# A change to a kernel

A Trainium2 kernel in Tile. Each change is traced through the code before it is run; then its result is given, and at the end why.

## The inputs

From the reference program:

~~~python
D_MODEL = 1024
BATCH = 1
SEQ = 256
DEPTH = 1
CHUNK = 64
N_HEADS_A = 4
HEAD_DIM_A = 64
WIDTH_A = N_HEADS_A * 2 * HEAD_DIM_A
Q_BLOCK = 128
N_HEADS_B = 8
HEAD_DIM_B = 64
WIDTH_B = N_HEADS_B * HEAD_DIM_B
N_PREV_CHUNKS = 8
REL_CLIP = 128
IN_COLS = 3 * WIDTH_A + 3 * WIDTH_B + 2 * D_MODEL
N_EXPERTS = 32
TOP_K = 4
D_FF = 1024
SWIGLU_ALPHA = 1.702
SWIGLU_LIMIT = 7.0
EXPERT_BLOCK = 128
DEEPNORM_ALPHA = (2 * DEPTH) ** 0.25
DEEPNORM_BETA = (8 * DEPTH) ** -0.25
LN_EPS = 1e-5
DEPTH_2 = 2
CONV_DIM = D_MODEL // 2
CONV_WIDTH = 3
HG_HEADS = 4
HG_DK = 128
HG_DV = (D_MODEL // 2) // HG_HEADS
HG_FDIM = HG_HEADS * HG_DK
HG_WIDTH = HG_HEADS * HG_DV
SB_HEADS = 16
SB_HEAD_DIM = D_MODEL // SB_HEADS
SB_WIDTH = SB_HEADS * SB_HEAD_DIM
D_FF_2 = 4 * D_MODEL
N_EVEN = (DEPTH_2 + 1) // 2
N_ODD = DEPTH_2 // 2
AB_IN = 3 * CONV_DIM + 2 * HG_FDIM + 2 * HG_WIDTH
AB_MIX = CONV_DIM + HG_WIDTH
EPS = 1e-6
_drawn_inputs = setup_inputs
def setup_inputs(seed=0):
    out = dict(first_inputs(seed))
    for name, value in second_inputs(seed + 1).items():
        if name != "x":
            out[name + "_2"] = value
    return out
def setup_inputs(seed=0):
    import zlib
    import numpy as np
    out = dict(_drawn_inputs(seed))
    spreads = {}
    factors = {'b_gate': 8.0,
     'lambda_q1': 24.707,
     'lambda_k1': 3.845,
     'lambda_q2': 4.682,
     'lambda_k2': 6.963,
     'subln_w': 5.234,
     'rel_bias': 8.0,
     'w_branch_b': 2.9,
     'b_router': 8.0,
     'b_exp_in': 8.0,
     'b_exp_out': 8.0,
     'norm_mix_2': 4.687,
     'norm_mlp_2': 23.16,
     'hg_norm_2': 64.0,
     'lb_logits_2': 7.597,
     'q_norm_2': 200.0,
     'k_norm_2': 200.0,
     'w_qkv_2': 8.0,
     'w_out_c_2': 8.0}
    for name, (base, spread) in spreads.items():
        noise = np.random.default_rng([zlib.crc32(name.encode()), seed]).standard_normal(out[name].shape)
        drawn = base * np.exp(spread * noise) if base else spread * noise
        out[name] = __import__('jax').numpy.asarray(drawn.astype(out[name].dtype))
    for name, factor in factors.items():
        out[name] = (out[name] * factor).astype(out[name].dtype)
    return out
~~~

## The kernel

This version passes the check below. Parts that the changes do not touch are left out, as marked.

~~~python
import math
from contextlib import ExitStack
import concourse.bass as bass
import concourse.tile as tile
from concourse import mybir
from concourse.bass import ds
from concourse._compat import with_exitstack
F32 = mybir.dt.float32
F32R = mybir.dt.float32r
I32 = mybir.dt.int32
U32 = mybir.dt.uint32
AF = mybir.ActivationFunctionType
ALU = mybir.AluOpType
AX = mybir.AxisListType
ET = mybir.EngineType
NE = 32
CAP = 64
ALPHA = 2.0 ** 0.25
LAM_INIT = 0.8 - 0.6 * math.exp(0.0)
NEG = -1.0e30
class Fill:
    def __init__(self):
        self.q = []
        self.rate = 1.0
        self.due = 0.0
    def add(self, g):
        self.q.append(g)
    def tick(self):
        self.due += self.rate
        while self.due >= 1.0:
            self.due -= 1.0
            self.one()
    def one(self):
        while self.q:
            try:
                next(self.q[0])
                return True
            except StopIteration:
                self.q.pop(0)
        return False
    def drain(self):
        while self.one():
            pass
        self.due = 0.0
class Spare:
    def __init__(self, first, second):
        self.first, self.second = first, second
    def __getitem__(self, key):
        _, r, c = key
        if r == 0:
            return self.first[:, c]
        q = c.start // 1024
        return self.second[q][:, c.start - 1024 * q:c.stop - 1024 * q]
# ... lines 54 to 60 left out
):
    nc = tc.nc
    V, S, G, T = nc.vector, nc.scalar, nc.gpsimd, nc.tensor
    PSUM = bass.MemoryType.PSUM
    const = ctx.enter_context(tc.tile_pool(name="const", bufs=1))
    act = ctx.enter_context(tc.tile_pool(name="act", bufs=1))
    ring = ctx.enter_context(tc.tile_pool(name="ring", bufs=3))
    wsp = ctx.enter_context(tc.tile_pool(name="wsp", bufs=2))
    t2 = ctx.enter_context(tc.tile_pool(name="t2", bufs=8))
    accp = ctx.enter_context(tc.tile_pool(name="accp", bufs=5))
    sm = ctx.enter_context(tc.tile_pool(name="sm", bufs=10))
    pp = ctx.enter_context(tc.tile_pool(name="pp", bufs=4, space=PSUM))
    dram = ctx.enter_context(tc.tile_pool(name="dram", bufs=1, space=bass.MemoryType.DRAM))
    def bank(name="bank", tag="b"):
        return pp.tile([128, 512], F32, tag=tag, name=name)
    def tmp(name, n=512, dt=F32):
        return t2.tile([128, 512], dt, tag="t", name=name)[:, :n]
    def small(name, n=32):
        return sm.tile([128, 64], F32, tag="m", name=name)[:, :n]
    def bc_rows(src, n):
        return bass.AP(tensor=src.tensor, offset=src.offset, ap=[[0, 128], [1, n]])
    def rows_of(src, n, w=128):
        return bass.AP(tensor=src.tensor, offset=src.offset, ap=[[w, n], [1, w]])
# ... lines 84 to 87 left out
    x_tm = act.tile([128, 2, 1024], F32, name="x_tm")
    h1 = act.tile([128, 2, 1024], F32, name="h1")
    bcs = act.tile([128, 2, 1024], F32, name="bcs")
# ... lines 91 to 94 left out
    ident = const.tile([128, 128], F32, name="ident")
# ... lines 96 to 98 left out
    def wload(src, shape_str, pool=None, parts=1, pin=False, **kw):
        s = (pool or ring).tile([128, 4096], F32, tag="w", name="w")
        n = 1
        for d in src.shape[1:]:
            n *= d
        view = s[:, 0:n].rearrange(shape_str, **kw)
        k = src.shape[1] // parts
        for i in range(parts):
            ins = nc.sync.dma_start(view[:, i * k:(i + 1) * k], src[:, i * k:(i + 1) * k])
            mark["SP"] = ins.ins
            if pin:
                keep(ins)
        return view
    def wcols(w, c0, ncol, k0=0, kc=8, pool=None, parts=1, pin=False):
        return wload(w[k0 * 128:(k0 + kc) * 128, c0:c0 + ncol].rearrange("(k p) n -> p k n", p=128),
                     "p (k n) -> p k n", k=kc, pool=pool, parts=parts, pin=pin)
# ... lines 115 to 119 left out
    raw1, raw2, rb = [accp.tile([128, 512], F32, tag="a", name=n) for n in ("raw1", "raw2", "rb")]
# ... lines 121 to 135 left out
    zero = const.tile([128, 1], F32, name="zero")
    V.memset(zero, 0.0)
    mhalf = const.tile([128, 1], F32, name="mhalf")
    V.memset(mhalf, -0.5)
    def rsqrt(dst, src, eps, scale=1.0):
        n = dst.shape[1]
        v, y, u = small("rsq_v", n), small("rsq_y", n), small("rsq_u", n)
        V.tensor_scalar(v, src, scale, eps, op0=ALU.mult, op1=ALU.add)
        V.tensor_scalar(u.bitcast(I32), v.bitcast(I32), 1, None, op0=ALU.arith_shift_right)
        V.tensor_scalar(y.bitcast(I32), u.bitcast(I32), -1.0, 1597463007.0, op0=ALU.mult, op1=ALU.add)
        for i in range(3):
            V.tensor_tensor(u, y, y, op=ALU.mult)
            V.scalar_tensor_tensor(u, v, -0.5, u, op0=ALU.mult, op1=ALU.mult)
            V.scalar_tensor_tensor(dst if i == 2 else y, u, 1.5, y, op0=ALU.add, op1=ALU.mult)
    def rsqrt_g(dst, src, eps, scale=1.0):
        n = dst.shape[1]
        v = small("rsq_v", n)
        V.tensor_scalar(v, src, scale, eps, op0=ALU.mult, op1=ALU.add)
        mark["G"] = G.tensor_tensor(dst, v, mhalf.to_broadcast([128, n]), op=ALU.pow).ins
    def stats(src, t, mv, name):
        st = small(name + "st", 12).rearrange("p (a k) -> p a k", a=2)
        for a in range(2):
            V.bn_stats(st[:, a, :], src[:, a * 512:(a + 1) * 512])
        return V.bn_aggr(mv[:, t, :], st).ins
    def split(hi, lo, src):
        mark["S"] = S.copy(hi, src).ins
        mark["V"] = V.tensor_tensor(lo, src, hi.bitcast(F32), op=ALU.subtract).ins
        return mark["V"]
    def two(a, c):
        return a[:, c:c + 2, :].rearrange("p a t -> p (a t)")
    def fm(src, evac, name, c0=0, n=8, tag="b"):
        for c in range(c0, c0 + n, 2):
            p = bank(name, tag)
            for t in range(2):
                for cc in range(2):
                    T.transpose(p[:, cc * 256 + t * 128:cc * 256 + (t + 1) * 128], src(t, c + cc), ident)
            last = evac(c, p)
            if c == c0:
                mark["first"] = last
        return last
    def evac_affine(xh, xl, g, b, keep=None):
        def f(c, p):
            v = tmp("aff") if keep is None else two(keep, c)
            S.activation(v[:, 0:256], p[:, 0:256], AF.Identity, bias=b[:, c:c + 1], scale=g[:, c:c + 1])
            V.tensor_scalar(v[:, 256:512], p[:, 256:512], g[:, c + 1:c + 2], b[:, c + 1:c + 2],
                            op0=ALU.mult, op1=ALU.add)
            if xh is not None:
                return split(two(xh, c), two(xl, c), v)
        return f
    hold, ready, deferred = [], [], []
    def wsplit(ws, k, n0):
        if ready:
            return ready.pop(0)
        wh = wsp.tile([128, 2, 512], F32R, tag="wh", name="wh")
        wl = wsp.tile([128, 2, 512], F32R, tag="wl", name="wl")
        with ExitStack() as held:
            for ins in hold.pop(0) if hold else ():
                held.enter_context(tc.issue_after(ins))
            split(wh, wl, ws[:, k:k + 2, n0:n0 + 512])
        return wh, wl
    def gemm_a(xh, xl, wk, outs, first=True, last=True):
        n = len(wk)
        for i in range(0, n, 2):
            ws, k, n0, _ = wk[i]
# ... lines 200 to 229 left out
    def whole(ws, n0=0, ks=range(8)):
        return [(ws, k, n0, k) for k in ks]
    def gemm_wide(ah, al, tiles, outs, side=iter(()), done=lambda n, t: None, cut=False):
        for i, (ws, c) in enumerate(tiles):
            if i == len(tiles) - 1:
                gemm_tail(ah, al, ws, c, outs, first=i == 0, done=done, cut=cut)
                return
            for n in range(2):
                gemm_a(ah, al, [(ws, k, 512 * n, c + k) for k in range(4)], outs[n], first=i == 0, last=False)
            next(side, None)
            fill.drain()
    def pieces(n, t, split=True):
        return [slice(0, 256), slice(256, 512)] if split and n == 1 and t == 1 else [slice(0, 512)]
# ... lines 243 to 262 left out
    def banks(name):
        return [bank(name, "g") for _ in range(2)]
    st1 = ExitStack()
    st2 = ExitStack()
    ring2 = st2.enter_context(tc.tile_pool(name="ring2", bufs=4, reuse_waits="tile"))
    ring3 = st2.enter_context(tc.tile_pool(name="ring3", bufs=1, reuse_waits="tile"))
    p1 = st1.enter_context(tc.tile_pool(name="p1", bufs=1))
    bias_b0 = p1.tile([128, 5, 256], F32, name="bias")
    xhl = ring2.tile([128, 2, 8, 256], F32R, tag="w", name="xhl")
    ohl = ring2.tile([128, 2, 2, 4, 256], F32R, tag="w", name="ohl")
    qk = ring2.tile([128, 4096], F32, tag="w", name="qk")
    vab = ring2.tile([128, 4096], F32, tag="w", name="vab")
    wa_t1 = ring3.tile([128, 2, 4, 512], F32, tag="w", name="wa")
# ... lines 276 to 278 left out
    def bias_b(h):
        return bias_b0[:, h] if h < 5 else bias_b1[:, h - 5]
# ... lines 281 to 292 left out
    vT0 = const.tile([128, 16], F32, name="vT0")
# ... lines 294 to 299 left out
    def spread(*srcs, eng=nc.sync):
        for i, v in enumerate(srcs):
            n = 2048 // len(srcs)
            eng.dma_start(bflat[:, i * n:(i + 1) * n], bc_rows(v, n))
    slot_i = const.tile([128, 64], F32, name="slot_i")
    G.iota(slot_i, pattern=[[1, 64]], base=0, channel_multiplier=0, allow_small_or_imprecise_dtypes=True)
    def qk_block(ws, i):
        o = banks("qkp")
        end = gemm_b(xh, xl, ws, 0, o)
        for m in range(2):
            dst = two(qkT[:, i], 2 * m)
            if i % 2 == 0:
                moved = S.activation(dst, o[m], AF.Copy, scale=0.125)
            else:
                moved = S.copy(dst, o[m])
        return end, moved.ins
    def v_block(ws, dst):
        o = banks("vp")
        gemm_a(xh, xl, whole(ws), o)
        for t in range(2):
            S.copy(dst[:, t], o[t])
# ... lines 321 to 323 left out
    with tc.issue_after(first_end):
        vT = const.tile([128, 128], F32, name="vT")
# ... lines 326 to 328 left out
        abT = const.tile([128, 96], F32, name="abT")
# ... lines 330 to 333 left out
    with tc.issue_after(after_v):
# ... lines 335 to 337 left out
        extd = dram.tile([8, 384], F32, name="extd")
# ... lines 339 to 342 left out
    with tc.issue_after(after_v), tc.issue_after(after_s):
        u_lt = const.tile([128, 128], F32, name="u_lt")
        V.tensor_scalar(u_lt, jp[:, 0:128], 0.0, None, op0=ALU.is_gt)
        ones = const.tile([128, 128], F32, name="ones")
# ... lines 347 to 351 left out
    with tc.issue_after(after_v), tc.issue_after(first_move):
        lam = const.tile([128, 1], F32, name="lam")
# ... lines 354 to 359 left out
        sub8 = const.tile([128, 1], F32, name="sub8")
        V.tensor_scalar(sub8, vT[:, 100:101], 1.0 - LAM_INIT, None, op0=ALU.mult)
    rtoe = h1.rearrange("p t n -> p (t n)").rearrange("p (h k) -> p h k", h=8)
    def softmax_pair(s, ps, bias_aps, nk, l, slope=1.0):
        for c in range(2):
            V.scalar_tensor_tensor(s[:, c, :nk], bias_aps[c], slope, ps[c][:, :nk], op0=ALU.mult, op1=ALU.add)
        m = small("smx", 2)
        V.tensor_reduce(m, s[:, :, :nk], axis=AX.X, op=ALU.max)
        nm_ = small("nm", 2)
        V.tensor_scalar(nm_, m, -1.0, None, op0=ALU.mult)
        for c in range(2):
            S.activation(s[:, c, :nk], s[:, c, :nk], AF.Exp, bias=nm_[:, c:c + 1], accum_out=l[:, c:c + 1])
    def scores(a, h, t):
        nk = 128 * (t + 1)
        ps = []
        for c in range(2):
            p = bank("sc")
            T.matmul(p[:, :nk], qkT[64 * c:64 * c + 64, a, h, t * 128:(t + 1) * 128],
                     qkT[64 * c:64 * c + 64, a + 1, h, 0:nk], start=True, stop=True)
            ps.append(p)
        return nk, ps
    def chain_a():
        ss = [small("ss", 4) for _ in range(2)]
        units = [(t, h) for t in range(2) for h in range(4)]
        held = {}
# ... lines 385 to 397 left out
        def second(u):
            t, h = u
            s = held.pop(u)
            p = bank("aT")
            for kt in range(t + 1):
                T.transpose(p[:, kt * 128:(kt + 1) * 128], s[:, 0, kt * 128:(kt + 1) * 128], ident)
            aT = tmp("aT", 256)
            S.copy(aT[:, :128 * (t + 1)], p[:, :128 * (t + 1)])
            held[u] = s, aT
        def third(u):
            t, h = u
            s, aT = held.pop(u)
            o = bank("oa")
            for kt in range(t + 1):
                T.matmul(o[:, 0:128], aT[:, kt * 128:(kt + 1) * 128], vA[:, kt, h * 128:(h + 1) * 128],
                         start=kt == 0, stop=kt == t)
            V.tensor_copy(oA[:, t, h * 128:(h + 1) * 128], o[:, 0:128])
            S.activation(s[:, 1, 0:128], o[:, 0:128], AF.Square, accum_out=ss[t][:, h:h + 1])
        def fin(t):
            r4 = small("r4", 4)
            rsqrt(r4, ss[t], 1e-5, 1.0 / 128.0)
            o3 = oA[:, t].rearrange("p (h d) -> p h d", h=4)
            V.tensor_tensor(o3, o3, r4[:, :, None].to_broadcast([128, 4, 128]), op=ALU.mult)
            p = bank("oaT")
            for h in range(4):
                T.transpose(p[:, h * 128:(h + 1) * 128], oA[:, t, h * 128:(h + 1) * 128], ident)
            v = tmp("oaS")
            V.tensor_scalar(v, p, sub8, None, op0=ALU.mult)
            split(ohl[:, 0, 0, :, t * 128:(t + 1) * 128], ohl[:, 0, 1, :, t * 128:(t + 1) * 128],
                  v.rearrange("p (h q) -> p h q", h=4))
        for i in range(len(units) + 2):
            if i < len(units):
                first(units[i])
                yield
            if 0 < i <= len(units):
                second(units[i - 1])
            if i > 1:
# ... lines 435 to 440 left out
    def chain_b():
        pT, held = {}, {}
        def first(j, t):
            nk, ps = scores(2, j, t)
            s = tmp("sB").rearrange("p (c k) -> p c k", c=2)
            l, r = small("l", 2), small("r", 2)
            softmax_pair(s, ps, [bias_b(2 * j + c)[:, 256 - nk:256] for c in range(2)], nk, l)
            V.reciprocal(r, l)
            for c in range(2):
                V.tensor_scalar(s[:, c, :nk], s[:, c, :nk], r[:, c:c + 1], None, op0=ALU.mult)
            held[j, t] = s
# ... lines 452 to 464 left out
        def third(j, t):
            if t:
                o = bank("ob")
                for c in range(2):
                    h = 2 * j + c
                    T.matmul(o[64 * c:64 * c + 64, 0:256], vB[:, 0, h * 64:(h + 1) * 64], pT[j][c][:, 0, :],
                             start=True, stop=False)
                    T.matmul(o[64 * c:64 * c + 64, 128:256], vB[:, 1, h * 64:(h + 1) * 64], pT[j][c][:, 1, 128:256],
                             start=False, stop=True)
                split(ohl[:, 1, 0, j, :], ohl[:, 1, 1, j, :], o[:, 0:256])
        units = [(j, t) for j in range(4) for t in range(2)]
        for i in range(len(units) + 2):
            if i < len(units):
                first(*units[i])
                yield
            if 0 < i <= len(units):
                second(*units[i - 1])
            if i > 1:
                third(*units[i - 2])
            yield
    silu_c = const.tile([128, 8], F32, name="silu_c")
    qsel = const.tile([128, 1], F32, name="qsel")
    V.tensor_reduce(qsel, ident[:, 0:128:32], axis=AX.X, op=ALU.add)
    modT = [const.tile([128, 48], F32, name=f"modT{l}") for l in range(2)]
    scl = [const.tile([128, 2, 8], F32, name=f"scl{l}") for l in range(2)]
    def ada_pool(pool, kp=4):
        return [lambda i: pool.tile([128, kp, 512], F32, tag="wa", name="wa"), True, kp]
    ada_ring = [lambda i: wa_t1[:, i], True, 4]
    pending = []
    def ada(items, late=True):
        def finish(l, j, acc, tag):
            v, hf = divmod(j, 2)
            p = bank("ada", tag)
            c = 8 * v + 4 * hf
            for q in range(4):
                T.matmul(p[:, q:q + 1], acc[:, q * 128:(q + 1) * 128], qsel, start=q == 0, stop=q == 3,
                         skip_group_check=True)
            V.tensor_tensor(modT[l][:, c:c + 4], p[:, 0:4], abT[:, 48 * l + c:48 * l + c + 4], op=ALU.add)
            if v in (1, 4) and hf:
                i = v // 3
                V.scalar_tensor_tensor(scl[l][:, i, :], modT[l][:, 8 * v:8 * v + 8], 1.0,
                                       vT[:, 32 + 16 * i + 8 * l:40 + 16 * i + 8 * l], op0=ALU.add, op1=ALU.mult)
        def flush(h):
            if h[1] // 2 in (2, 5):
                pending.append(h)
            else:
                finish(*h)
        def load(l, j, i, pin=False):
            w = ada_ring[0](i)
            r = 128 * ada_ring[2]
            ins = nc.gpsimd.dma_start(w, ada_w_2[l, r * i:r * (i + 1), 512 * j:512 * (j + 1)]
                                      .rearrange("(k p) n -> p k n", p=128))
            if pin:
                keep(ins)
            return w
        held, got = [], None
        for n, (l, j, tag) in enumerate(items):
            if len(held) > 2:
                flush(held.pop(0))
            if late and n == len(items) - 1:
                while held:
                    flush(held.pop(0))
                yield
            if got is None:
                got = [load(l, j, i, True) for i in range(2)]
                yield
            kp = ada_ring[2]
            nxt = []
            pa = bank("adp", tag)
            for i in range(8 // kp):
                for r in range(kp):
                    k = kp * i + r
                    q = 32 * (k % 4)
                    T.matmul(pa[q:q + 32, :], silu_c[:, k:k + 1].to_broadcast([128, 32]), got[i][:, r, :],
                             start=k < 4, stop=k >= 4, skip_group_check=True)
                if i + 2 < 8 // kp:
                    got.append(load(l, j, i + 2))
                elif ada_ring[1] and n + 1 < len(items):
                    nxt.append(load(*items[n + 1][0:2], i + 2 - 8 // kp))
            acc = accp.tile([128, 512], F32, tag="a", name="adacc")
            S.copy(acc, pa)
            got = nxt or None
            held.append((l, j, acc, tag))
            yield
# ... lines 549 to 551 left out
    def finish_rows(last=False):
        if last:
            late_rows.extend(gate_row(*h) for h in drain(iter(())))
        while late_rows:
            late_rows.pop(0)()
    def gate_cols(j):
        return gate[:, j // 6, 512 * (j % 2):512 * (j % 2) + 512]
    def gate_row(l, j, acc, tag):
        p = bank("ada", tag)
        g = gate_cols(j)
        keep(T.matmul(p, qsel.to_broadcast([128, 128]), acc, start=True, stop=True))
        return lambda: V.tensor_tensor(g, g, p, op=ALU.add)
    def drain_into(side):
        for _ in side:
            pass
    def drain(side):
        drain_into(side)
        taken = list(pending)
        pending.clear()
        return taken
# ... lines 572 to 596 left out
    rr = const.tile([128, 2, 32], F32, name="rr")
    gw = const.tile([128, 2, 32], F32, name="gw")
    cnt = const.tile([128, 32], F32, name="cnt")
    wr = const.tile([128, 8, 32], F32, name="wr")
    brt = const.tile([128, 32], F32, name="brt")
# ... lines 602 to 638 left out
    def evac_plain(c, p):
        split(two(xh, c), two(xl, c), p)
    fm(lambda t, c: mg[:, t, c * 128:(c + 1) * 128], evac_plain, "mT")
    wo = [wcols(w_out[0], 0, 1024, k0=4 * i, kc=4, pool=ring, pin=True) for i in range(2)]
    spread(ln1_g, ln1_b)
    o = [banks("wo") for _ in range(2)]
    def join(n, t):
        V.scalar_tensor_tensor(x_tm[:, t, 512 * n:512 * (n + 1)], x_tm[:, t, 512 * n:512 * (n + 1)], ALPHA, o[n][t],
                               op0=ALU.mult, op1=ALU.add)
# ... lines 648 to 650 left out
    i8 = const.tile([128, 2, 8], U32, name="i8")
    f8 = small("f8", 16).rearrange("p (t k) -> p t k", t=2)
    Mr = const.tile([128, 2, 32], F32R, name="M")
    M = Mr.bitcast(F32)
# ... lines 655 to 658 left out
    bi = accp.tile([128, 512], F32, tag="a", name="bi")
    keep(nc.sync.dma_start(bi, b_exp_in[0].rearrange("e (q n) -> (e q) n", q=4)))
    first_acc = [(bank("pg", "g"), bank("pu", "g")) for _ in range(2)]
    def expert_bias(p, oh, q, pin=lambda i: i, halves=(0, 1)):
        for hv in halves:
            pin(T.matmul(p[64 * hv:64 * hv + 64, :], oh[:, q + hv:q + hv + 1].to_broadcast([128, 64]), bi,
                         start=True, stop=False))
    def first_bias(e, i, halves=(0, 1)):
        expert_bias(first_acc[e][i], ident[:, 4 * e:4 * e + 4], 2 * i, keep, halves)
    pl = bank("lg")
    h1T = [tmp("h1T") for _ in range(4)]
    mv = small("ln1mv", 4).rearrange("p (t k) -> p t k", t=2)
    rs = small("ln1r", 2)
    for t in range(2):
        stats(x_tm[:, t], t, mv, "ln1")
        rsqrt_g(rs[:, t:t + 1], mv[:, t, 1:2], 1e-5)
        normed = V.tensor_scalar(x_tm[:, t], x_tm[:, t], mv[:, t, 0:1], rs[:, t:t + 1], op0=ALU.subtract, op1=ALU.mult).ins
    first_bias(0, 0)
    for t in range(2):
        for hf in range(2):
            p = bank("h1T")
            for c in range(4):
                keep(T.transpose(p[:, c * 128:(c + 1) * 128], x_tm[:, t, (4 * hf + c) * 128:(4 * hf + c + 1) * 128],
                                 ident))
            if hf:
                S.copy(h1T[2 * t + 1], p)
            else:
                V.tensor_copy(h1T[2 * t], p)
        if t == 0:
            with tc.issue_after(normed):
                V.tensor_tensor(h1[:, 0], x_tm[:, 0], bcs[:, 0], op=ALU.mult)
        for k in range(8):
            keep(T.matmul(pl[:, 32 * t:32 * t + 32], h1T[2 * t + k // 4][:, (k % 4) * 128:(k % 4 + 1) * 128], wr[:, k, :], start=k == 0,
                          stop=k == 7, skip_group_check=True))
        V.tensor_tensor(lg[:, t], pl[:, 32 * t:32 * t + 32], brt, op=ALU.add)
        V.max(m8[:, t], lg[:, t])
        V.max_index(i8[:, t], m8[:, t], lg[:, t])
        V.tensor_copy(f8[:, t], i8[:, t])
        V.tensor_scalar(Mr[:, t], slot_i[:, 0:32], f8[:, t, 0:1], None, op0=ALU.is_equal)
        for j in range(1, 4):
            V.scalar_tensor_tensor(Mr[:, t], slot_i[:, 0:32], f8[:, t, j:j + 1], M[:, t],
                                   op0=ALU.is_equal, op1=ALU.add)
    with tc.issue_after(mark["G"]):
        G.tensor_tensor(h1[:, 1], x_tm[:, 1], bcs[:, 0], op=ALU.mult)
        for t in (1, 0):
            G.tensor_tensor(h1[:, t], h1[:, t], bcs[:, 1], op=ALU.add)
    first_bias(0, 1)
    first_bias(1, 0)
    pr = bank("rank")
    keep(T.matmul(pr[:, 0:64], ur, Mr.rearrange("p t e -> p (t e)"), start=True, stop=False, skip_group_check=True))
    keep(T.matmul(pr[:, 32:64], onr, Mr[:, 0], start=False, stop=False, skip_group_check=True))
    keep(T.matmul(pr[:, 64:96], onr, Mr[:, 0], start=False, stop=False, skip_group_check=True))
    keep(T.matmul(pr[:, 64:96], onr, Mr[:, 1], start=False, stop=True, skip_group_check=True))
    V.scalar_tensor_tensor(rr, pr[:, 0:64].rearrange("p (t e) -> p t e", t=2), 1.0, M, op0=ALU.add, op1=ALU.mult)
    V.tensor_scalar(rr, rr, -1.0, None, op0=ALU.add)
    first_bias(1, 1)
    V.tensor_copy(cnt, pr[:, 64:96])
    st1.close()
    bo = []
    def load_bo():
        for n in range(2):
            bo.append(accp.tile([128, 512], F32, tag="a", name="bo")[0:32])
            nc.gpsimd.dma_start(bo[n], b_exp_out[0, :, 512 * n:512 * (n + 1)])
    n_tile = [0]
    def w_exp(e, only2=False):
        wi = w_exp_in[0, e] if isinstance(e, int) else w_exp_in[0, ds(e, 1)].rearrange("o k n -> (o k) n")
        wo_ = w_exp_out[0, e] if isinstance(e, int) else w_exp_out[0, ds(e, 1)].rearrange("o k n -> (o k) n")
        def pick():
            if only2:
                return ring2
            m = n_tile[0]
            n_tile[0] += 1
            return (ring2, ring, ring2, ring2, ring, ring3, ring, ring2)[m % 8] if m < 119 else (
                ring, ring, ring, ring2, ring2, ring3, ring2, ring2)[(m + 1) % 8]
        def tin(i):
            return wload(wi[i * 256:(i + 1) * 256, :].rearrange("(p r) n -> p r n", r=2), "p (r n) -> p r n", r=2,
                         pool=pick(), pin=not only2 and n_tile[0] <= 8,
                         parts=2 if isinstance(e, int) and e == NE - 1 and i > 1 else 1)
        def tout(i):
            return wload(wo_[i * 512:(i + 1) * 512, :].rearrange("(p r) n -> p r n", r=4), "p (r n) -> p r n", r=4,
                         pool=pick(), pin=not only2 and n_tile[0] <= 8,
                         parts=4 if isinstance(e, int) and e == NE - 1 and i == 1 else 1)
        def spare():
            src = wi[512:768, :].rearrange("(p r) n -> p r n", r=2)
            a = x_tm.rearrange("p t n -> p (t n)")
            b = [wsp.tile([128, 1024], F32, tag="wl", name="ws") for _ in range(2)]
            keep(nc.sync.dma_start(a, src[:, 0]))
            for q in range(2):
                keep(nc.sync.dma_start(b[q], src[:, 1, 1024 * q:1024 * (q + 1)]))
            return Spare(a, b)
        if isinstance(e, int) and e == 1:
            return [lambda: tin(0), lambda: tin(1), spare, lambda: tin(3)] + [lambda i=i: tout(i) for i in range(2)]
        return [lambda i=i: tin(i) for i in range(4)] + [lambda i=i: tout(i) for i in range(2)]
    def w_all(ld):
        w = [f() for f in ld]
        return w[0:4], w[4:6]
    def gather(rank_aps, pin=lambda i: i):
        n = len(rank_aps)
        xg = wsp.tile([128, 8, 128], F32, tag="wh", name="xg")
        sel = tmp("sel", 256).rearrange("p (t s) -> p t s", t=2)
        for t in range(2):
            for a in range(n):
                mark["sel"] = V.tensor_scalar(sel[:, t, a * 64:(a + 1) * 64], slot_i, rank_aps[a][:, t:t + 1], None,
                                              op0=ALU.is_equal).ins
        w = 64 * n
        for hf in range(2):
            p = bank("xg")
            for kc in range(4):
                i, r = divmod(4 * hf + kc, 2)
                for t in range(2):
                    pin(T.matmul(p[:, kc * 128:kc * 128 + w], h1[:, t, 256 * i + r:256 * (i + 1):2], sel[:, t, 0:w],
                                 start=t == 0, stop=t == 1))
            S.copy(xg[:, 4 * hf:4 * hf + 4, 0:w], p.rearrange("p (k s) -> p k s", k=4)[:, :, 0:w])
        return xg
    def spread_sel(rank_ap, gate_ap):
        sd = tmp("sd", 256).rearrange("p (t s) -> p t s", t=2)
        for t in range(2):
            for d_ in range(2):
                V.tensor_scalar(sd[:, t, d_ * 64:(d_ + 1) * 64], slot_i, rank_ap[:, t:t + 1], gate_ap[:, t:t + 1],
                                op0=ALU.is_equal, op1=ALU.mult)
        p2_ = bank("sT")
        for t in range(2):
            T.transpose(p2_[:, t * 128:(t + 1) * 128], sd[:, t], ident)
        sT = tmp("sTs", 256)
        S.copy(sT, p2_[:, 0:256])
        return sT
    def expert(xg, a, sel_, oh, tin, tout, mid=None, acc=None, sums=None, ahead=None):
        sT = sel_()
        pg_, pu_ = acc or (bank("pg", "g"), bank("pu", "g"))
        if acc is None:
            expert_bias(pg_, oh, 0)
            expert_bias(pu_, oh, 2)
        for i in range(4):
            for r, p, b0 in ((0, pg_, 0), (0, pu_, 1024), (1, pg_, 0), (1, pu_, 1024)) if i < 3 else (
                    (0, pg_, 0), (1, pg_, 0), (0, pu_, 1024), (1, pu_, 1024)):
                for hv in range(2):
                    up = T.matmul(p[64 * hv:64 * hv + 64, :], xg[:, 2 * i + r, a * 64:(a + 1) * 64],
                                  tin[i][:, r, b0 + hv * 512:b0 + (hv + 1) * 512], start=False, stop=i == 3 and r == 1)
            if i == 0:
                mark["up"] = up.ins
# ... lines 799 to 802 left out
        def take_sum(t, after):
            if sums is not None:
                with tc.issue_after(after):
                    for j in range(2):
                        p = bank("pc", "bg"[t])
                        T.matmul(p, ident, facc[:, t, j * 512:(j + 1) * 512], start=True, stop=False)
                        sums[t, j] = p
# ... lines 810 to 826 left out
        py = bank("py")
        for i in range(2):
            for r in range(4):
                for j in range(2):
                    T.matmul(py[64 * j:64 * j + 64, :], aT[:, r * 128 + i * 64:r * 128 + (i + 1) * 64],
                             tout[i][:, r, j * 512:(j + 1) * 512], start=i == 0 and r == 0, stop=i == 1 and r == 3)
        ys = tmp("ys")
        S.copy(ys, py)
        for t in range(2):
            pc = []
            for j in range(2):
                p = sums[t, j] if sums else bank("pc")
                T.matmul(p, sT[64 * j:64 * j + 64, t * 128:(t + 1) * 128], ys[64 * j:64 * j + 64, :],
                         start=not sums, stop=True)
                pc.append(p)
            for j in range(0 if sums else 2):
                f = facc[:, t, j * 512:(j + 1) * 512]
                V.tensor_tensor(f, f, pc[j], op=ALU.add)
    xg = gather([rr[:, :, 0]], keep)
    first_sel = mark["sel"]
    nm = small("nmx", 2)
# ... lines 848 to 858 left out
    def facc_init():
        next(ada0, None)
        with tc.issue_after(first_sel):
            for t in range(2):
                V.tensor_scalar(facc[:, t], h1[:, t], ALPHA, None, op0=ALU.mult)
    def ln2_rows():
        for i, v in enumerate((ln2_g, ln2_b)):
            for n in range(2):
                row = tmp("row")[0:1]
                nc.gpsimd.dma_start(row, rows_of(v[0:1, 512 * n:512 * (n + 1)], 1, 512))
                p = bank("row")
                T.matmul(p, ones[0:1, :], row, start=True, stop=True)
                S.copy(x_tm[:, i, 512 * n:512 * (n + 1)], p)
    def out_bias():
        pg = bank("gT")
        for t in range(2):
            T.transpose(pg[0:32, t * 128:(t + 1) * 128], gw[:, t], ident)
        gT = tmp("gTs", 256)
        V.tensor_copy(gT[0:32], pg[0:32, 0:256])
        for t in range(2):
            for n in range(2):
                p = bank("fi")
                T.matmul(p, gT[0:32, t * 128:(t + 1) * 128], bo[n], start=True, stop=True)
                f = facc[:, t, n * 512:(n + 1) * 512]
                V.tensor_tensor(f, f, p, op=ALU.add)
    tab = const.tile([128, 2, 16], F32, name="tab")
    ti = const.tile([128, 20], I32, name="ti")
    row_f = const.tile([128, 1], F32, name="row_f")
    lbl = const.tile([128, 2, 4], F32, name="lbl")
    late = ctx.enter_context(tc.tile_pool(name="late", bufs=1, side="right"))
    u_gt = late.tile([128, 128], F32R, name="u_gt")
    zmask = late.tile([128, 128], F32R, name="zmask")
    st_m = ExitStack()
    masks = st_m.enter_context(tc.tile_pool(name="mask", bufs=1, side="right")).tile([128, 5, 128], I32, name="masks")
    def later_consts():
        G.iota(row_f, pattern=[[1, 1]], base=0, channel_multiplier=1, allow_small_or_imprecise_dtypes=True)
        nb = small("nb", 32)
        V.tensor_scalar(nb, cnt, float(CAP), None, op0=ALU.is_gt)
        for m in (2, 3):
            V.scalar_tensor_tensor(nb, cnt, float(m * CAP), nb, op0=ALU.is_gt, op1=ALU.add)
        cum = small("cum", 32)
        V.tensor_tensor_scan(cum, ones[:, 0:32], nb, 0.0, op0=ALU.mult, op1=ALU.add)
        pre = small("pre", 32)
        V.tensor_tensor(pre, cum, nb, op=ALU.subtract)
        ia = tmp("ia").rearrange("p (j e) -> p j e", j=16)
        ib = tmp("ib").rearrange("p (j e) -> p j e", j=16)
        jb = slot_i[:, 0:16, None].to_broadcast([128, 16, 32])
        V.tensor_tensor(ia, jb, pre[:, None, :].to_broadcast([128, 16, 32]), op=ALU.is_ge)
        V.tensor_tensor(ib, jb, cum[:, None, :].to_broadcast([128, 16, 32]), op=ALU.is_lt)
        V.tensor_tensor(ia, ia, ib, op=ALU.mult)
        V.tensor_tensor(ib, ia, slot_i[:, None, 0:32].to_broadcast([128, 16, 32]), op=ALU.mult)
        V.tensor_reduce(tab[:, 0], ib, axis=AX.X, op=ALU.add)
        V.tensor_tensor(ib, ia, pre[:, None, :].to_broadcast([128, 16, 32]), op=ALU.mult)
        V.tensor_reduce(tab[:, 1], ib, axis=AX.X, op=ALU.add)
        V.tensor_tensor(tab[:, 1], slot_i[:, 0:16], tab[:, 1], op=ALU.subtract)
        V.tensor_scalar(tab[:, 1], tab[:, 1], 1.0, float(CAP), op0=ALU.add, op1=ALU.mult)
        V.tensor_copy(ti[:, 0:16], tab[:, 0])
        V.tensor_copy(ti[:, 16:17], cum[:, 31:32])
        jp2 = tmp("jp2", 128, I32)
        G.iota(jp2, pattern=[[1, 128]], base=0, channel_multiplier=-1)
        V.tensor_scalar(u_gt, jp2, 0.0, None, op0=ALU.is_lt)
        V.tensor_scalar(zmask, jp2, 0.0, NEG, op0=ALU.is_le, op1=ALU.mult)
        col = tmp("col", 128, I32)
        G.iota(col, pattern=[[1, 128]], base=0, channel_multiplier=0)
        row_i = small("row_i", 1).bitcast(I32)
        G.iota(row_i, pattern=[[1, 1]], base=0, channel_multiplier=1)
        for i, sh in enumerate((4, 3, 2, 1, 0)):
            ci, ri = tmp("ci", 128, I32), small("ri", 1).bitcast(I32)
            V.tensor_scalar(ci, col, sh, None, op0=ALU.arith_shift_right)
            V.tensor_scalar(ri, row_i, sh, None, op0=ALU.arith_shift_right)
            rf = small("rf", 1)
            V.tensor_copy(rf, ri)
            V.tensor_scalar(masks[:, i, :], ci, rf, None, op0=ALU.is_equal)
        for i in range(4):
            V.tensor_tensor(masks[:, i, :], masks[:, i, :], masks[:, i + 1, :], op=ALU.subtract)
            V.tensor_tensor(masks[:, i, :], masks[:, i, :], u_lt, op=ALU.mult)
        lb = small("lb", 12).rearrange("p (a c) -> p a c", a=3)
        lmx = small("lmx", 4)
        lt = vT[:, 88:100].rearrange("p (a c) -> p a c", a=3)
        V.tensor_tensor(lmx, lt[:, 0], lt[:, 1], op=ALU.max)
        V.tensor_tensor(lmx, lmx, lt[:, 2], op=ALU.max)
        V.tensor_tensor(lb, lt, lmx[:, None, :].to_broadcast([128, 3, 4]), op=ALU.subtract)
        S.activation(lb, lb, AF.Exp)
        lsum = small("lsum", 4)
        V.tensor_tensor(lsum, lb[:, 0], lb[:, 1], op=ALU.add)
        V.tensor_tensor(lsum, lsum, lb[:, 2], op=ALU.add)
        V.reciprocal(lsum, lsum)
        V.tensor_tensor(lbl[:, 0], lb[:, 0], lsum, op=ALU.mult)
        V.tensor_scalar(lbl[:, 1], lbl[:, 0], -1.0, 1.0, op0=ALU.mult, op1=ALU.add)
    sums, xg1 = {}, []
    def after_first():
        with tc.issue_after(mark["up"]):
            xg1.append(gather([rr[:, :, 1]]))
        facc_init()
    last_acc, last_sel = [], []
    def before_last():
        ee = NE - 1
        with tc.issue_after(mark["ups"]):
            last_acc.extend([bank("pg", "g"), bank("pu", "g")])
            for i in range(2):
                expert_bias(last_acc[i], ident[:, 4 * ee:4 * ee + 4], 2 * i)
            last_sel.append(spread_sel(rr[:, :, ee], gw[:, :, ee]))
    def pairs_of(e0, e1, xg, got=None):
        for e in range(e0, e1, 2):
            nxt = None
            for a in range(2):
                ee = e + a
                ld = w_exp(ee)
                if got is not None:
                    w = got + [f() for f in ld[3:]]
                    got = None
                    tin, tout = w[0:4], w[4:6]
                else:
                    tin, tout = w_all(ld)
                if ee == 1:
                    xg = xg1.pop()
                mid = {0: after_first, 2: load_bo, 4: ln2_rows, 6: out_bias}.get(ee)
                acc = first_acc[ee] if ee < 2 else last_acc if ee == NE - 1 else None
                expert(xg, a if e else 0, last_sel.pop if ee == NE - 1 else lambda: spread_sel(rr[:, :, ee], gw[:, :, ee]),
                       ident[:, 4 * ee:4 * ee + 4], tin, tout, mid, acc, sums if ee == NE - 1 else None,
                       before_last if ee == NE - 2 else None)
                if a == 0 and e + 2 < NE:
                    with tc.issue_after(mark["up"]):
                        nxt = gather([rr[:, :, e + 2 + b] for b in range(2)])
            xg = nxt
            if e == 0:
                later_consts()
        return xg
    xg = pairs_of(0, 20, xg)
    got = [f() for f in w_exp(20)[0:3]]
    with tc.issue_after(mark["SP"]):
        n_over = nc.values_load(ti[0:1, 16:17], min_val=0, max_val=15)
    with tc.For_i(0, n_over, 1) as it:
        eo = nc.values_load(ti[0:1, ds(it, 1)], engines=(ET.SP,), min_val=0, max_val=NE - 1)
        cur = small("cur", 2)
        V.tensor_copy(cur, tab[:, :, ds(it, 1)].rearrange("p a o -> p (a o)"))
        oh = small("oh", 32)
        V.tensor_scalar(oh, slot_i[:, 0:32], cur[:, 0:1], None, op0=ALU.is_equal)
        e4, ohc = small("e4", 4), small("ohc", 4)
        V.tensor_scalar(e4[:, 0:1], cur[:, 0:1], 4.0, None, op0=ALU.mult)
        V.tensor_scalar(e4, slot_i[:, 0:4], e4[:, 0:1], None, op0=ALU.add)
        V.tensor_scalar(ohc, e4, row_f, None, op0=ALU.is_equal)
        sel2 = small("sel2", 64).rearrange("p (t e) -> p t e", t=2)
        rk, gk = small("rk", 2), small("gk", 2)
        for src, dst in ((rr, rk), (gw, gk)):
            V.tensor_tensor(sel2, src, oh[:, None, :].to_broadcast([128, 2, 32]), op=ALU.mult)
            V.tensor_reduce(dst, sel2, axis=AX.X, op=ALU.add)
        V.tensor_scalar(rk, rk, cur[:, 1:2], None, op0=ALU.subtract)
        xo = gather([rk])
        tin, tout = w_all(w_exp(eo, only2=True))
        expert(xo, 0, lambda: spread_sel(rk, gk), ohc, tin, tout)
    pairs_of(20, NE, xg, got)
    w_ahead = [wcols(w_in_ab_2[0], 2048, 512), wcols(w_in_ab_2[0], 1536, 512), wcols(w_in_ab_2[0], 2560, 512)]
    st2.close()
    xr = facc
    st3 = ExitStack()
    p3 = st3.enter_context(tc.tile_pool(name="p3", bufs=1, reuse_waits="tile"))
    xhl = p3.tile([128, 2, 8, 256], F32R, name="xhl3")
    xh, xl = xhl[:, 0], xhl[:, 1]
    def norm_fm(l, i, ws, side, tag="b", rtag="g", order=((0, 0), (0, 1), (1, 0), (1, 1)),
                early=False):
        ss = small("nss", 6).rearrange("p (t n) -> p t n", t=2)
        rs, v = small("nrs", 2), small("nv", 2)
        ps = [bank("nT", tag) for _ in range(4)]
        pb, rb = bank("rb", rtag), tmp("rb", 256)
        sp = [[wsp.tile([128, 2, 512], F32R, tag=w, name=w) for w in ("wh", "wl")] for _ in range(2)]
        ready.extend(sp)
        gates = drain(iter(()))
        rows = []
        if early:
            for q in range(2):
                keep(S.copy(sp[q][0], ws[:, 2 * q:2 * q + 2, 0:512]))
            rows.append(gate_row(*gates.pop(0)))
        for n, t in order:
            if (n, t) == order[2] and not early:
                keep(S.copy(sp[0][0], ws[:, 0:2, 0:512]))
            for cs in pieces(n, t, not early):
                cols = slice(n * 512 + cs.start, n * 512 + cs.stop)
                q = n + (cs.start > 0)
                keep(S.activation(h1[:, t, cols], xr[:, t, cols], AF.Square, scale=1.0 / 32.0,
                                  accum_out=ss[:, t, q:q + 1]))
        if not early:
            keep(S.copy(sp[1][0], ws[:, 2:4, 0:512]))
        for n, t in order:
            for c in range(4 * n, 4 * n + 4):
                keep(T.transpose(ps[c // 2][:, (c % 2) * 256 + t * 128:(c % 2) * 256 + (t + 1) * 128],
                                 xr[:, t, c * 128:(c + 1) * 128], ident))
        for t in range(2):
            nv = V.scalar_tensor_tensor(v[:, t:t + 1], ss[:, t, 0:1], 1e-6, ss[:, t, 1:2], op0=ALU.add, op1=ALU.add)
            if t == 1 and not early:
                nv = V.tensor_tensor(v[:, t:t + 1], v[:, t:t + 1], ss[:, t, 2:3], op=ALU.add)
            last = G.tensor_tensor(rs[:, t:t + 1], v[:, t:t + 1], mhalf, op=ALU.pow)
# ... lines 1051 to 1065 left out
        def col(a, c):
            return a[:, c:c + 1]
# ... lines 1068 to 1076 left out
    def resid(o, t, n, i, store=False):
        for cs in pieces(n, t):
            cols = slice(512 * n + cs.start, 512 * n + cs.stop)
            y = tmp("res")[:, 0:cs.stop - cs.start]
            V.tensor_tensor(y, o[:, cs], gate[:, i, cols], op=ALU.mult)
            xa = xr[:, t, cols]
            mark["x"] = V.tensor_tensor(xa, xa, y, op=ALU.add).ins
            if store:
                nc.sync.dma_start(out[0, t * 128:(t + 1) * 128, cols], xa)
    def mlp(l, last, w_first, items, then=lambda side: None):
        with tc.tile_pool(name="pm", bufs=2, reuse_waits="tile") as pm, tc.tile_pool(name="ram", bufs=2, reuse_waits="tile") as ram:
            ada_ring[:] = ada_pool(ram)
            acc = [[bank("acc") for _ in range(2)] for _ in range(2)]
            def up(f):
# ... lines 1091 to 1095 left out
                hh = pm.tile([128, 2, 4, 256], F32R, tag="hh", name="hh")
# ... lines 1097 to 1118 left out
    p4 = st.enter_context(tc.tile_pool(name="p4", bufs=1, reuse_waits="tile"))
    hq, hk, hb, hE, hM = [p4.tile([128, 4, 256], F32, name=f"fq{i}") for i in range(5)]
    yhl = p4.tile([128, 2, 8, 256], F32R, name="yhl")
    yh, yl = yhl[:, 0], yhl[:, 1]
    vv, sg_ = h1[:, 0].rearrange("p (t n) -> p t n", t=2), h1[:, 1].rearrange("p (t n) -> p t n", t=2)
    AT = p4.tile([128, 2, 4, 128], F32, name="AT")
    A01 = p4.tile([128, 4, 128], F32, name="A01")
    uu = p4.tile([128, 4, 258], F32, name="uu")
    cvs = [p4.tile([128, 512], F32, name=f"cv{m}") for m in range(2)]
    mv = small("ln2mv", 4).rearrange("p (t k) -> p t k", t=2)
    rs = small("ln2r", 2)
    def centre(t):
        for n in range(2):
            cols = slice(512 * n, 512 * (n + 1))
            V.scalar_tensor_tensor(xr[:, t, cols], sums[t, n], mv[:, t, 0:1], x_tm[:, 0, cols], op0=ALU.subtract,
                                   op1=ALU.mult)
# ... lines 1135 to 1147 left out
    ada_ring[:] = ada_pool(st.enter_context(tc.tile_pool(name="ra4", bufs=2, reuse_waits="tile")))
# ... lines 1149 to 1170 left out
    def flat(a):
        return a.rearrange("p h t -> p (h t)")
    def pairs(t, lhs, rhs):
        p = bank("lv")
        for h in range(4):
            T.matmul(p[:, h * 128:(h + 1) * 128], lhs[:, h, t * 128:(t + 1) * 128],
                     rhs[:, h, t * 128:(t + 1) * 128], start=True, stop=True)
        return p.rearrange("p (h t) -> p h t", h=4)
    def upper(a, sz):
        return a.rearrange("p (n s) -> p n s", s=sz)[:, :, sz // 2:]
# ... lines 1181 to 1257 left out
    def hg_cols(c0, name, w=None, wide=False):
        w = wcols(w_in_ab_2[0], c0, 512) if w is None else w
        o = banks(name)
        if wide:
            gemm_a(xh, xl, whole(w), o)
        else:
            gemm_b(xh, xl, w, 0, o)
        return o
# ... lines 1266 to 1300 left out
    def proj_out(l, ah, al, w, order, side):
        tiles = [(wcols(w, 0, 1024, k0=4 * i, kc=4), 4 * i) for i in order]
        o = [banks("po") for _ in range(2)]
        gemm_wide(ah, al, tiles, o, side, lambda n, t: resid(o[n][t], t, n, 0), cut=True)
        w_first = wcols(mlp_w1_2[l], 0, 512)
        norm_fm(l, 1, w_first, side)
        return w_first
    def second_norm(side):
        w = [wcols(w_qkv_2[0], 1024 * i, 512) for i in range(2)]
        norm_fm(1, 0, w[0], side, "g", "b")
        return w
# ... lines 1312 to 1316 left out
    p5 = st.enter_context(tc.tile_pool(name="p5", bufs=1, reuse_waits="tile"))
    vv = h1
    qk5 = p5.tile([128, 2, 2, 512], F32, name="qk5")
    qkT5 = p5.tile([128, 2, 8, 256], F32, name="qkT5")
    ohl5 = p5.tile([128, 2, 8, 256], F32R, name="ohl5")
    io = st_m.enter_context(tc.tile_pool(name="io", bufs=1, side="right")).tile([128, 2, 128], F32R, name="io")
# ... lines 1323 to 1325 left out
    zp = st.enter_context(tc.tile_pool(name="zp", bufs=2, reuse_waits="tile"))
    ada_ring[:] = ada_pool(st.enter_context(tc.tile_pool(name="ra5", bufs=2)), 2)
    ada1 = ada([(1, j, "g" if j > 9 else "b") for j in (7, 8, 9, 10, 11)])
    next(ada1, None)
    def qk_half(i, hf):
        wq = wcols(w_qkv_2[0], 1024 * i + 512 * hf, 512) if hf else w_first[i]
        o = banks("qk5")
        gemm_a(xh, xl, whole(wq), o)
        finish_rows(i == 0 and hf == 1)
        def evac():
            for t in range(2):
                S.copy(qk5[:, i, t], o[t])
                sq = tmp("sq")
                S.activation(sq, o[t], AF.Square)
                V.tensor_reduce(ss5[hf][:, i, t], sq.rearrange("p (h d) -> p h d", h=8), axis=AX.X, op=ALU.add)
        deferred.append(evac)
    def v_half(hf):
        wv = wcols(w_qkv_2[0], 2048 + 512 * hf, 512)
        o = banks("v5")
        gemm_a(xh, xl, whole(wv), o)
        for t in range(2):
            S.copy(vv[:, t, 512 * hf:512 * (hf + 1)], o[t])
    ss5 = [small("ss5", 32).rearrange("p (i t h) -> p i t h", i=2, t=2) for _ in range(2)]
    def chain_s(hf):
# ... lines 1350 to 1361 left out
            def ev(c, p, i=i):
                V.tensor_scalar(two(qkT5[:, i], 4 * hf + c), p, vT[:, 101 + i:102 + i],
                                0.125 if i == 0 else 1.0, op0=ALU.mult, op1=ALU.mult)
            fm(lambda t, c, i=i: qk5[:, i, t, c * 128:(c + 1) * 128], ev, "qkT5", n=4)
            yield
        held = {}
        def first(c):
            Z = zp.tile([128, 2, 384], F32, tag="Z", name="Z")
            E = zp.tile([128, 2, 384], F32, tag="E", name="E")
            L = zp.tile([128, 2, 384], F32, tag="L", name="L")
# ... lines 1372 to 1388 left out
            Lh, Ll = [zp.tile([128, 2, 384], F32R, tag=n[0], name=n) for n in ("Eh", "Ll")]
            split(Lh, Ll, L)
            held[c] = Z, (Lh, Ll)
        def second(c):
            Z, Ls = held[c]
            p0, p1 = [bank("pl").rearrange("p (a k) -> p a k", a=2) for _ in range(2)]
            p1 = p1[:, :, 0:128]
            for i, l in enumerate(Ls):
                T.matmul(p0, u_gt, l[:, :, 0:256], start=i == 0, stop=False, skip_group_check=True)
                T.matmul(p0[:, :, 128:256], ones_r, l[:, :, 256:384], start=False, stop=i == 1, skip_group_check=True)
                T.matmul(p1, u_gt, l[:, :, 256:384], start=i == 0, stop=i == 1, skip_group_check=True)
            V.tensor_tensor(Z[:, :, 0:256], Z[:, :, 0:256], p0, op=ALU.subtract)
            V.tensor_tensor(Z[:, :, 256:384], Z[:, :, 256:384], p1, op=ALU.subtract)
            S.activation(Z, Z, AF.Exp)
        def third(c):
            Z, _ = held.pop(c)
            po = bank("po5")
            for a in range(2):
                h = 2 * c + a
                T.matmul(po[64 * a:64 * a + 64, 0:256], vv[:, 0, h * 64:(h + 1) * 64], Z[:, a, 0:256],
                         start=True, stop=False)
                T.matmul(po[64 * a:64 * a + 64, 128:256], vv[:, 1, h * 64:(h + 1) * 64], Z[:, a, 256:384],
                         start=False, stop=True)
            split(ohl5[:, 0, c], ohl5[:, 1, c], po[:, 0:256])
# ... lines 1413 to 1442 left out
_INS = ['x', 'ln_in_g', 'ln_in_b', 'w_in', 'b_gate', 'lambda_q1', 'lambda_k1', 'lambda_q2', 'lambda_k2',
# ... lines 1444 to 1447 left out
_OUTS = [((1, 256, 1024), 'float32')]
def kernel(**inputs):
# ... lines 1450 to 1456 left out
    for name in _INS:
        a = _np.ascontiguousarray(inputs[name])
        arrays[f"in_{name}_dram"] = a
        args.append(nc.dram_tensor(f"in_{name}_dram", a.shape, _mybir.dt.from_np(a.dtype), kind="ExternalInput").ap())
    for i, (shape, dtype) in enumerate(_OUTS):
        dt = _mybir.dt.from_np(_np.dtype(dtype))
        args.append(nc.dram_tensor(f"out_{i}_dram", shape, dt, kind="ExternalOutput").ap())
# ... lines 1464 to 1468 left out
~~~

## The check

Each version is built for the chip and then run in the instruction-level simulator with its race detector on. The run must end, and the outputs must be finite and agree with the reference within bounds. A version can fail by a data race, a semaphore race, a deadlock, NaN or inf, wrong values, a read of memory that it has not written, or a refusal by the build. The simulator fills memory that was never written with NaN and refuses most reads of bytes that still belong to an earlier tile. Tile gives a tile its slot at its first write; tiles of one tag take their slots in the order in which the code first writes them, while other ready work may be reordered; a deadlock over slots is found when the kernel is built.

## Change 1, to the kernel above

~~~diff
--- before.py
+++ after.py
@@ -725,11 +725,11 @@
         wo_ = w_exp_out[0, e] if isinstance(e, int) else w_exp_out[0, ds(e, 1)].rearrange("o k n -> (o k) n")
         def pick():
             if only2:
-                return ring2
+                return ring3
             m = n_tile[0]
             n_tile[0] += 1
-            return (ring2, ring, ring2, ring2, ring, ring3, ring, ring2)[m % 8] if m < 119 else (
-                ring, ring, ring, ring2, ring2, ring3, ring2, ring2)[(m + 1) % 8]
+            return ((ring2, ring, ring2, ring2, ring, ring3, ring, ring2) if m < 16 else
+                    (ring2, ring, ring2, ring2, ring, ring2, ring3, ring))[m % 8]
         def tin(i):
             return wload(wi[i * 256:(i + 1) * 256, :].rearrange("(p r) n -> p r n", r=2), "p (r n) -> p r n", r=2,
                          pool=pick(), pin=not only2 and n_tile[0] <= 8,
@@ -958,18 +958,16 @@
             for i in range(2):
                 expert_bias(last_acc[i], ident[:, 4 * ee:4 * ee + 4], 2 * i)
             last_sel.append(spread_sel(rr[:, :, ee], gw[:, :, ee]))
-    def pairs_of(e0, e1, xg, got=None):
+    def pairs_of(e0, e1, xg, got=()):
+        got = list(got)
         for e in range(e0, e1, 2):
             nxt = None
             for a in range(2):
                 ee = e + a
-                ld = w_exp(ee)
-                if got is not None:
-                    w = got + [f() for f in ld[3:]]
-                    got = None
-                    tin, tout = w[0:4], w[4:6]
-                else:
-                    tin, tout = w_all(ld)
+                w = got[0:6]
+                got = got[6:]
+                w = w + [f() for f in w_exp(ee)[len(w):]]
+                tin, tout = w[0:4], w[4:6]
                 if ee == 1:
                     xg = xg1.pop()
                 mid = {0: after_first, 2: load_bo, 4: ln2_rows, 6: out_bias}.get(ee)
@@ -985,7 +983,7 @@
                 later_consts()
         return xg
     xg = pairs_of(0, 20, xg)
-    got = [f() for f in w_exp(20)[0:3]]
+    got = [f() for f in w_exp(20) + w_exp(21)[0:1]]
     with tc.issue_after(mark["SP"]):
         n_over = nc.values_load(ti[0:1, 16:17], min_val=0, max_val=15)
     with tc.For_i(0, n_over, 1) as it:
~~~

### Trace

1. The diff, hunk by hunk.
- Hunk 1a: `only2` loads, used only in the `For_i` body, move from `ring2` (bufs=4) to `ring3` (bufs=1). The tag is "w" and the shape is [128, 4096] F32.
- Hunk 1b: the pool pattern in `pick()` changes. For m < 16 the old first pattern stays. For m ≥ 16 it is (ring2, ring, ring2, ring2, ring, ring2, ring3, ring)[m % 8].
- Hunk 2: `pairs_of` takes `got` as a list and consumes up to six tiles per expert.
- Hunk 3: the prefetch before the loop grows from 3 tiles to 7, all six of expert 20 and `tin(0)` of expert 21.
- No PSUM bank or shape changes. The slots touched are tag "w" in `ring` (3), `ring2` (4) and `ring3` (1).

2. Counter m. `pick()` adds one per non-`only2` load. Expert 0 takes m = 0..5. Expert 1 uses `spare` for its third tile and takes m = 6..10. Expert e ≥ 2 takes m = 6e−1 .. 6e+4, so expert 19 ends at 118 and expert 20 starts at 119. This agrees with the constant `m < 119` of the passing code. Expert 31 ends at 190.

3. What the passing code held across the loop. For m = 119, 120, 121, (m+1) % 8 = 0, 1, 2, which gives ring, ring, ring. That filled the three `ring` slots and left all four `ring2` slots to the loop body.

4. What the new prefetch holds.
- m = 119, index 7: ring
- m = 120, index 0: ring2
- m = 121, index 1: ring
- m = 122, index 2: ring2
- m = 123, index 3: ring2
- m = 124, index 4: ring
- m = 125, index 5: ring2

The totals are ring 3 of 3, ring2 4 of 4, and ring3 0 of 1. Is a slot missing for the prefetch? The earlier holders are tiles of experts up to 19, all read in `pairs_of(0, 20, xg)` before the loop, so each is released. The seven tiles fit exactly, and their readers come after the loop. The one free "w" slot during the loop is that of `ring3`. Its last user before the loop is m = 118 (index 6), `tout(1)` of expert 19, which the `py` matmuls of that expert read.

5. Loop body with one slot. `tin, tout = w_all(w_exp(eo, only2=True))` makes six tiles T0..T3, O0, O1 on `ring3`. `eo` is not an int, so `parts` is 1 and each tile is written by one `nc.sync.dma_start`. `pin` is False. A tile gets its slot at its first write, in code order, so T1's DMA waits for T0's release, T2's for T1's, and so on. Does any reader of an earlier tile need a later tile, which would close a cycle?
- The up loop is `for i in range(4):`, and each trip reads `tin[i][:, r, b0 + hv * 512:...]` alone. Trip 0 has 8 matmuls on T0, trip 1 has 8 on T1, and trip 3 reads T3 in a different inner order.
- T0's matmuls need `xo`, the `expert_bias` starts and the banks `pg_`, `pu_`. None of these comes from `ring3`.
- The down loop is `for i in range(2):` outermost, with `tout[i][:, r, j * 512:(j + 1) * 512]`. That gives 8 matmuls on O0 and then 8 on O1.
- O0's DMA waits for T3's last matmul. `aT` depends on `pg_` and `pu_`, not on O0.

The chain is T0 load, T0 reads, T1 load, and so on to O1 reads. It is serial and has no cycle. The passing code already had six tiles on four slots in this body, so slot reuse inside a trip is not new; the depth falls to one and the read order above permits it.

6. Accumulation across the stalls. `pg_` and `pu_` stay open from `start=True` in `expert_bias` to `stop=i == 3 and r == 1`. Each is a live tile with its own bank of tag "g". The flags and the order of the matmuls are unchanged, and the waits only add time between them.

7. Does the sync queue block something the readers need? In the body it carries the `values_load` of `eo` first, then the six loads in order. The printed part of `expert` issues no DMA on that queue, and `mid` is None here. Lines 799 to 802 and 810 to 826 of `expert` are left out. `ahead` and `sums` are None for this call as well.

8. Trips of the loop. On trip 0, T0 takes the slot freed by m = 118. On a middle trip and on the last trip, T0 follows O1 of the trip before, across a back edge that drains all engines. With `n_over` = 0 the body is skipped and the prefetched tiles are untouched. After the loop, m = 126 (index 6) is `tin(1)` of expert 21 on `ring3`, following O1. Its DMA writes all 4096 columns (2 × 2048) before the first read.

9. Size of the `ring3` slot. `wa_t1` is 2 × 4 × 512 × 4 = 16384 bytes and a "w" tile is 4096 × 4 = 16384 bytes. No pool grows. Is `wa_t1` still live in the loop? The tile at m = 5 goes to `ring3` in both versions, so `wa_t1` has to be released before expert 0 finishes, long before the loop.

10. New pattern for m ≥ 16, outside the loop. Expert 2 has m = 11..16: ring2, ring, ring3, ring2(m = 14, index 6 is ring), so corrected in full: m = 11 ring2, 12 ring, 13 ring3, 14 ring, 15 ring2, 16 ring2. After that, `ring3` is used at m = 22, 30, ..., 190. Tiles are read in the order of m, each finished before the next begins, as in step 5. A load therefore waits only on tiles with smaller m, whose reads need nothing later. Any pattern is free of cycles under that order. The last tile, m = 190, is on `ring3` with 4 parts of r = 1 each, which cover the tile. `w_ahead` on `ring` waits for tiles of experts 30 and 31, which are all read.

11. The `got` bookkeeping.
- First call: `got` is empty, so `w_exp(ee)[0:]` loads six tiles, with `spare` for ee = 1.
- Second call, ee = 20: `w = got[0:6]` is the six tiles of expert 20 and `w_exp(20)[6:]` is empty.
- ee = 21: `w` holds its `tin(0)`, and `[1:]` adds tin 1..3 and tout 0..1 in order.
- ee = 22 onward: `got` is empty again.

`w_exp` only builds lambdas, so the extra call moves no counter. In `w_exp(20) + w_exp(21)[0:1]` the slice binds first, which gives a list of 7, and each closure has its own `wi`. Every expert gets its own weights.

12. The neighbour on the sync queue. `mark["SP"]` is now the load at m = 125, and `values_load` of `n_over` is queued behind it. That load needs a `ring2` slot held by expert 19 (m = 113 ring, 114 ring2, 115 ring2, 116 ring, 117 ring2, 118 ring3). The ring2 loads at 120, 122, 123 and 125 replace 112, 114, 115 and 117. Tile 117 is `tout(0)` of expert 19, read without any need of `n_over`. `ti` is written in `later_consts` after the first pair. The wait ends before the loop starts.

13. Weighing. No printed line gives a race, an unwritten read or wrong weights, and space is unchanged. The riskiest new access is the six loop loads through the single `ring3` slot while all seven other slots are held. It is closed by `for i in range(4):` and `for i in range(2):` being outermost, so each tile's reads end before the next tile is needed. A slot deadlock at build is the fault that remains possible, through unseen lines. The forecast is a pass.

Verdict before the run: it passes the check (chance of passing: 80 in 100).

### Result

The version passed the check. It also gave the right result on a Trainium2 chip.

## Why change 1 passed

A near version deadlocked:

~~~text
DeadlockException: Deadlock detected!
Tile w_4880 (needed by I-4817, BassTileLoopBlock from kernel.py::989) is waiting for a slot of tag 'w' (without tag= or offset=, a tile's tag is its name) of pool 'ring3' (bufs=1); all of that tag's slots are held by w_4789.
Tile w_5110 (needed by I-5111, InstDMACopy from kernel.py::107) is waiting for a slot of tag 'w' (without tag= or offset=, a tile's tag is its name) of pool 'ring2' (bufs=4); all of that tag's slots are held by w_4791, w_4795, w_4797, w_4801.
[cut]
~~~

From that version to this one:

~~~diff
--- before.py
+++ after.py
@@ -730,5 +730,5 @@
             n_tile[0] += 1
             return ((ring2, ring, ring2, ring2, ring, ring3, ring, ring2) if m < 16 else
-                    (ring2, ring, ring2, ring2, ring, ring2, ring, ring3))[m % 8]
+                    (ring2, ring, ring2, ring2, ring, ring2, ring3, ring))[m % 8]
         def tin(i):
             return wload(wi[i * 256:(i + 1) * 256, :].rearrange("(p r) n -> p r n", r=2), "p (r n) -> p r n", r=2,
~~~

The rule comes from the code and from the near version's message: every slot that the loop body needs for its own tiles must be free of other tiles whose readers have to wait for the loop. The body's six loads go to `ring3` (`if only2: return ring3`), which has one slot. The prefetch `w_exp(20) + w_exp(21)[0:1]` takes m = 119..125, indices 7, 0, 1, 2, 3, 4, 5, and holds those tiles until after the loop.

Here the pattern ends `ring2, ring3, ring`. The prefetch fills ring 3 of 3 and ring2 4 of 4. Index 6, the only `ring3` entry, falls at m = 118 (expert 19, read before the loop) and m = 126 (after it). Inside the body, `for i in range(4):` and `for i in range(2):` read one tile at a time, so one slot serves.

In the near version the pattern ends `ring2, ring, ring3`, so m = 119, `tin(0)` of expert 20, takes the `ring3` slot. Its readers follow the loop, and the loop needs that slot. The message shows this: w_4880, needed by the loop block I-4817, waits on `ring3`, held by w_4789. The tile numbers in the message fit two per load: 4789, 4791, 4795, 4797 and 4801 match m = 119, 120, 122, 123 and 125, which makes w_4789 that tile. w_5110 waits on `ring2`, held by the four tiles at m = 120, 122, 123, 125; this follows from the first wait. The build stopped there, so no program was made.

The trace in hindsight. Step 4 decided it: the prefetch holds ring 3, ring2 4, ring3 0. Step 5 showed that one slot serves the body.

Step 10 is too broad in "Any pattern is free of cycles under that order". The reads of the prefetched tiles wait for the loop, and the near version, which differs only in the pattern, deadlocked. Its first listing also puts m = 14 on ring2; the corrected list in the same step, with m = 14 on ring, is the right one.

Steps 5 and 7 leaned on `expert`, partly left out. The build and run settle the doubt about a slot deadlock through those lines.

To carry over. When loads are prefetched across a `For_i` and pools are picked by a counter, run the counter over the prefetched tiles and count held slots per pool. In the pool that the loop body uses, every slot that the body needs for its own tiles must be free of other tiles whose readers have to wait for the loop.
